# A change to a kernel

A Trainium2 kernel in raw Bass. Each change is traced through the code before it is run; then its result is given, and at the end why.

## The inputs

From the reference program:

~~~python
D_MODEL = 2048
BATCH = 1
SEQ = 256
DEPTH = 1
DEC_BATCH = 8
DEC_SEQ = 8
PAST_LEN = 2048
PAGE_SIZE = 128
HEAD_DIM = 128
FOX_HEADS = 8
FOX_WIDTH = FOX_HEADS * HEAD_DIM
NSA_HEADS = 8
NSA_KV_GROUPS = 2
HEADS_PER_GROUP = NSA_HEADS // NSA_KV_GROUPS
NSA_WIDTH = NSA_HEADS * HEAD_DIM
KV_WIDTH = NSA_KV_GROUPS * HEAD_DIM
N_NSA_BRANCHES = 3
N_MIXERS = 2
CMP_BLOCK = 32
CMP_STRIDE = 16
SEL_BLOCK = 64
N_SELECT = 16
N_LOCAL_SEL = 2
WINDOW = 512
N_GROUPS = 4
EXPERTS_PER_GROUP = 8
N_EXPERTS = N_GROUPS * EXPERTS_PER_GROUP
TOP_K_IN_GROUP = 2
D_FF_EXPERT = 256
ROPE_THETA = 10000.0
NORM_EPS = 1e-6
Q_BLOCK = 128
SEL_Q_BLOCK = 32
POOL_NUM = 5
POOL_DEN = 4
NEG_INF = -1e30
FORCE_SCORE = 1e9
IN_SIZES = (FOX_WIDTH, FOX_WIDTH, FOX_WIDTH, FOX_HEADS, NSA_WIDTH, KV_WIDTH, KV_WIDTH, KV_WIDTH, KV_WIDTH, KV_WIDTH, KV_WIDTH, NSA_HEADS * N_NSA_BRANCHES, N_MIXERS * D_MODEL)
IN_COLS = sum(IN_SIZES)
kernel_name = 'fox_nsa_gated_hybrid_hier_moe_step'
F32 = jnp.float32
~~~

The reference program's inputs, by name, type and shape:

~~~text
x_prompt: float32 [1, 256, 2048]
x_sample: float32 [8, 8, 2048]
cache_fox_k: float32 [1, 160, 128, 8, 128]
cache_fox_v: float32 [1, 160, 128, 8, 128]
cache_fox_logf: float32 [1, 160, 128, 8]
cache_cmp_k: float32 [1, 160, 128, 2, 128]
cache_cmp_v: float32 [1, 160, 128, 2, 128]
cache_slc_k: float32 [1, 160, 128, 2, 128]
cache_slc_v: float32 [1, 160, 128, 2, 128]
cache_win_k: float32 [1, 8, 512, 2, 128]
cache_win_v: float32 [1, 8, 512, 2, 128]
page_table: int32 [8, 16]
norm_mix: float32 [1, 2048]
w_in: float32 [1, 2048, 9760]
fox_f_bias: float32 [1, 8]
fox_q_norm: float32 [1, 128]
fox_k_norm: float32 [1, 128]
nsa_q_norm: float32 [1, 128]
nsa_k_norm: float32 [1, 128]
cmp_pos_k: float32 [1, 32, 128]
cmp_w1_k: float32 [1, 4096, 128]
cmp_w2_k: float32 [1, 128, 128]
cmp_pos_v: float32 [1, 32, 128]
cmp_w1_v: float32 [1, 4096, 128]
cmp_w2_v: float32 [1, 128, 128]
nsa_gate_bias: float32 [1, 24]
w_up_fox: float32 [1, 1024, 2048]
w_up_nsa: float32 [1, 1024, 2048]
w_out: float32 [1, 2048, 2048]
norm_ffn: float32 [1, 2048]
w_router_group: float32 [1, 2048, 4]
b_router_group: float32 [1, 4]
w_router_expert: float32 [1, 2048, 32]
b_router_expert: float32 [1, 32]
w_gate_e: float32 [1, 32, 2048, 256]
w_up_e: float32 [1, 32, 2048, 256]
w_down_e: float32 [1, 32, 256, 2048]
~~~

## The kernel

This version passes the check below. Parts that the changes do not touch are left out, as marked.

~~~python
from contextlib import ExitStack
import numpy as np
import concourse.bass as bass
from concourse import mybir
FP32 = mybir.dt.float32
I32 = mybir.dt.int32
ALU = mybir.AluOpType
ACT = mybir.ActivationFunctionType
AX = mybir.AxisListType
P = 128
DM = 2048
KD = DM // P
TP, NB, NT = 256, 8, 8
TS = NB * NT
T = TP + TS
FH, G, R = 8, 2, 4
H = G * R
PAGES, PAST = 16, 2048
NPHYS = 160
WIN = 512
CBLK, CSTR, SELB, NSEL = 32, 16, 64, 16
NC_S = (PAST + NT - CBLK) // CSTR + 1
NC_P = (TP - CBLK) // CSTR + 1
# ... lines 24 to 37 left out
C_LAYOUT = [("ident", P), ("ones", P), ("rot", P), ("tri", P), ("pageoff", P), ("cos", T), ("sin", T),
            ("causal", 384), ("cmpmask", 2 * NC_P), ("cmpvis", 2 * NC_P),
            ("newtri", TS), ("ofseq", TS), ("cover", NSB), ("before", NSB * NSB),
            ("blockof", PAGES * P), ("row_of", P), ("row_win", P), ("row_new", NT), ("row_rep", 32)]
C_AT = {}
# ... lines 43 to 48 left out
P_LAYOUT = [("norm_mix", KD), ("norm_ffn", KD), ("gain", NQK), ("smallbias", 1), ("pos_k", CBLK), ("pos_v", CBLK),
            ("w2_k", P), ("w2_v", P)]
P_AT = {}
_at = 0
for _name, _n in P_LAYOUT:
    P_AT[_name] = (_at, _n)
    _at += _n
P_COLS = _at
class Chain:
    def __init__(self, eng, sem):
        self.eng, self.sem, self.n = eng, sem, 0
    def __call__(self, ins):
        ins.then_inc(self.sem, 1)
        self.n = self.n + 1
        self.eng.wait_ge(self.sem, self.n)
# ... lines 64 to 67 left out
class Pieces:
    def __init__(self, region):
        self.region, self.at = region, 0
    def __call__(self, *shape):
        n = int(np.prod(shape[1:]))
        assert self.at + n <= self.region.shape[1], "the region is full"
        ap = self.region[0:shape[0], self.at:self.at + n]
        self.at += n
# ... lines 76 to 80 left out
class Mem:
    def __init__(self, nc, ctx, mixer):
        def keep(name, *shape, dt=FP32):
            return ctx.enter_context(nc.sbuf_tensor(name, list(shape), dt))
        def sb(name, *shape, dt=FP32):
            return mixer.enter_context(nc.sbuf_tensor(name, list(shape), dt))
        def sem(name):
            return ctx.enter_context(nc.semaphore(name))
        self.cst = keep("cst", P, C_KEEP)
        self.par = keep("par", P, P_COLS)
# ... lines 91 to 107 left out
        self.selmask_all = sb("selmask", P, PAGES * P)
        self.blockof = self.selmask_all[0:NSB, :]
        self.ncum = sb("ncum", P, NB, PAGES, FH)
        self.posc = sb("posc", P, 2)
# ... lines 112 to 122 left out
        self.rows_in = sem("decode_rows_in")
# ... lines 124 to 130 left out
        self.pages = sb("pages", 1, NB * PAGES, dt=I32)
# ... lines 132 to 134 left out
        self.w1_again = (a[:, extra:extra + CBLK * P],
# ... lines 136 to 141 left out
        self.c_in, self.lf_in = sem("c_in"), sem("lf_in")
        self.gw_in = [sem(f"gw_in{s}") for s in range(3)]
        self.bank = ctx.enter_context(nc.psum_tensor("bank", [P, 8, 512], FP32))
        self.small_in = sem("small_in")
# ... lines 146 to 149 left out
    def c(self, name, rows=P):
        at, n = C_AT[name]
        return self.cst[0:rows, at:at + n]
    def p(self, name):
        at, n = P_AT[name]
        return self.par[:, at:at + n]
def compress_stage(nc, m, a):
    with ExitStack() as ctx:
        def sem(name):
            return ctx.enter_context(nc.semaphore(name))
        NU = NB
        HALF = CBLK // 2
        rows = [x[:, 0:8192].rearrange("p (c i e n) -> p c i e n", c=2 * PAGES, i=HALF, e=2)
                for x in (m.flat, m.zt[:, :, :].rearrange("p j t -> p (j t)"))]
        vtf = m.vt[:, :, :, :].rearrange("p a b c -> p (a b c)")
        ahead = vtf[:, 0:HALF * 256].rearrange("p (i c n) -> p i c n", i=HALF, c=2 * PAGES)
        room = Pieces(m.selmask_all)
        hid, low = room(P, 2, 512), room(P, 256)
# ... lines 168 to 173 stand in the diff
        pos_done, pre_done, ahead_read = sem("pos_done"), sem("pre_done"), sem("ahead_read")
        act_ready, out_done, out_kept = sem("act_ready"), sem("out_done"), sem("out_kept")
        dve_step, sum_ready, w_sum_ready, diff_ready = (
            sem("dve_step"), sem("sum_ready"), sem("w_sum_ready"), sem("diff_ready"))
        sqx_ready, norm_done, rs_ready = sem("sqx_ready"), sem("norm_done"), sem("rs_ready")
# ... lines 179 to 187 stand in the diff
                    eng.wait_ge(pre_done, u - 1)
                eng.dma_start(rows[u % 2][:, e * PAGES + pg, :, :, :].rearrange("p i e n -> p (i e n)"),
                              a["cmp_kv"][bass.ds(v, 1), kv, :, :].rearrange("o p n -> (o p) n")
                              ).then_inc(rows_in[u % 2], 16)
        @block.sync
        def _(sp):
            sp.dma_start(m.pages[:, :], a["pages"]).then_inc(m.small_in, 16)
            sp.dma_start(m.cst[:, :], a["consts"][:, 0:C_KEEP]).then_inc(m.small_in, 16)
            sp.dma_start(m.par[:, :], a["params"]).then_inc(m.small_in, 16)
            sp.dma_start(m.wring[:, 0:2, :].rearrange("p s n -> p (s n)"), a["w1_k"]).then_inc(m.w1_in[0], 16)
            sp.wait_ge(m.small_in, 48)
            load(sp, 0, 0)
            sp.dma_start(m.wring[:, 2:4, :].rearrange("p s n -> p (s n)"), a["w1_v"]).then_inc(m.w1_in[1], 16)
            load(sp, 1, 0)
            for c in range(4):
                sp.dma_start(m.ut[:, 4 * c:4 * c + 4, :], a["x_t"][:, 4 * c:4 * c + 4, :]).then_inc(m.small_in, 16)
            for u in range(2, NU):
                load(sp, u, 0)
# ... lines 206 to 224 stand in the diff
                    nc.tensor.matmul(m.bank[:, 4, :], m.p("w2_k"), hid[:, 0, :], start=True, stop=True).then_inc(out_done, 1)
                else:
                    for e in range(2):
                        for g in range(G):
                            at = (2 * g + e) * P
                            last = nc.tensor.matmul(m.bank[0:NC_S, 5, (2 * e + g) * P:(2 * e + g + 1) * P],
                                                    hid[:, 1, at:at + NC_S], m.p("w2_v"), start=True, stop=True)
                    last.then_inc(out_done, 1)
            def chain(out, w, src):
                for l in range(HALF):
                    last = nc.tensor.matmul(out, w[:, l, :], src[l], start=(l == 0), stop=(l == HALF - 1))
                return last
            position(0)
# ... lines 238 to 244 stand in the diff
                if u == 0:
                    position(1)
                if u >= 2:
                    second(u - 2)
# ... lines 249 to 254 stand in the diff
                if u - 1 in NORM_AT:
                    r = NORM_AT[u - 1]
                    pe.wait_ge(sqx_ready, r + 1)
                    for k in range(4):
# ... lines 259 to 262 left out
            second(NU - 1)
        @block.scalar
        def _(act):
            act.wait_ge(m.small_in, 48)
            load(act, 0, 1)
# ... lines 268 to 279 stand in the diff
                    r = NORM_AT[u]
                    act.wait_ge(m.small_in, 112)
                    if r >= 2:
                        act.wait_ge(norm_done, r - 1)
                    nc.scalar.activation(sqx[r % 2], m.ut[:, 4 * r:4 * r + 4, :], ACT.Square).then_inc(sqx_ready, 1)
                if u == 6:
                    act.wait_ge(norm_done, 4)
                    act.wait_ge(w_sum_ready, 2)
                    nc.scalar.activation(rs, m.bank[:, 7, 0:T], ACT.Sqrt, bias=m.eps[:, :], scale=1.0 / DM
                                         ).then_inc(rs_ready, 1)
        @block.vector
        def _(dve):
            step = Chain(dve, dve_step)
            def weights(kv):
                dve.wait_ge(m.w1_in[kv], 16)
                nc.vector.tensor_tensor(w_sum[kv], w1[kv][:, 0:HALF, :], w1[kv][:, HALF:CBLK, :], ALU.add
# ... lines 296 to 302 stand in the diff
                odd = r[:, :, :, 1, :].rearrange("p c i (g j) -> p c i g j", g=G)
                even = r[:, :, :, 0, :].rearrange("p c i (g j) -> p c i g j", g=G)
                for g in range(G):
                    nc.vector.tensor_tensor(out[:, :, :, g, 0:3], even[:, :, :, g, 1:4], odd[:, :, :, g, 0:3], ALU.subtract)
                for e in range(2):
                    c = slice(e * PAGES, e * PAGES + PAGES - 1)
                    nxt = slice(e * PAGES + 1, e * PAGES + PAGES)
# ... lines 310 to 314 left out
            def sums(u):
# ... lines 316 to 320 left out
                out = hid[:, s, :].rearrange("p (g c j e) -> p c g j e", g=G, c=2 * PAGES, e=2)
                mine = low.rearrange("p (c g j) -> p c g j", c=2 * PAGES, g=G)
                for e, part in ((0, m.bank[:, s, 256:512]), (1, m.bank[:, 2 + s, 0:256])):
                    last = nc.vector.tensor_tensor(out[:, :, :, :, e], part.rearrange("p (c g j) -> p c g j", c=2 * PAGES, g=G),
                                                   mine, ALU.add)
                last.then_inc(sum_ready, 1)
            def keep(u):
                pair, kv = u // 2, u % 2
                dve.wait_ge(out_done, u + 1)
                if kv == 0:
# ... lines 331 to 339 left out
            for u in range(NU):
# ... lines 341 to 347 left out
                if u == 7:
                    dve.wait_ge(rs_ready, 1)
                    nc.vector.reciprocal(rs, rs).then_inc(rs_ready, 1)
                    dve.wait_ge(rs_ready, 2)
                    for k in range(KD):
                        nc.vector.scalar_tensor_tensor(out=m.ut[:, k, :], in0=m.ut[:, k, :],
                                                       scalar=m.p("norm_mix")[:, k:k + 1], in1=rs, op0=ALU.mult, op1=ALU.mult)
# ... lines 355 to 357 left out
def project_stage(nc, m, a):
    with ExitStack() as ctx:
        def sem(name):
            return ctx.enter_context(nc.semaphore(name))
# ... lines 362 to 368 left out
        w1 = [[w1k[:, l * P:(l + 1) * P] for l in range(CBLK)],
              [w1v0[:, l * P:(l + 1) * P] if l < 20 else w1v1[:, (l - 20) * P:(l - 19) * P] for l in range(CBLK)]]
# ... lines 371 to 387 left out
        block = ctx.enter_context(nc.Block())
        @block.sync
        def _(sp):
            for s in range(2, SLOTS):
                sp.dma_start(m.wring[:, s, :], a["w_proj"][s, :, :]).then_inc(m.w_in[s], 16)
            sp.dma_start(wsmall, a["w_small"].rearrange("p (k c) -> p k c", k=KD)).then_inc(csw_in, 16)
            at = C_AT["cos"][0]
            sp.dma_start(cs, a["consts"][:, at:at + 2 * T].rearrange("p (a t) -> p a t", a=2)).then_inc(csw_in, 16)
            def rings(first, end):
                with sp.Fori(first, end) as i:
                    for s in range(SLOTS):
                        sp.wait_ge(z_done, i * SLOTS + s - SLOTS + 1)
                        sp.dma_start(m.wring[:, s, :], a["w_proj"][bass.ds(i * SLOTS + s, 1), :, :].rearrange(
                            "o p n -> (o p) n")).then_inc(m.w_in[s], 16)
            rings(1, 4)
            sp.wait_ge(small_done, 1)
            sp.dma_start(w1k, a["w1_k"]).then_inc(m.w1_in[0], 16)
            sp.dma_start(w1v0, a["w1_v"][:, 0:20 * P]).then_inc(m.w1_in[1], 16)
            sp.dma_start(w1v1, a["w1_v"][:, 20 * P:CBLK * P]).then_inc(m.w1_in[1], 16)
            rings(4, 6)
            extra0, extra1 = C_AT["causal"][0], C_AT["blockof"][0]
            sp.dma_start(m.cc, a["consts"][:, extra0:extra1]).then_inc(m.c_in, 16)
            rings(6, NW // SLOTS)
            sp.wait_ge(small_ready, 2)
            sp.dma_start(a["logf"], m.small[0:FH, :]).then_inc(m.stores, 16)
            for s in range(3):
                sp.wait_ge(z_done, NW - SLOTS + s + 1)
                sp.dma_start(m.wring[:, s, :], a["w_gate"][s, :, :]).then_inc(m.gw_in[s], 16)
# ... lines 416 to 425 stand in the diff
                               ).then_inc(m.lf_in, 16)
        @block.tensor
        def _(pe):
            def product(n, s):
                pe.wait_ge(m.w_in[s], n * 4 - 4 * s + 16 * (base[s] + 1) if not isinstance(n, int)
# ... lines 431 to 437 left out
            for n in range(NW + 1):
# ... lines 439 to 446 left out
                if n == NQK + 1:
                    pe.wait_ge(small_ready, 2)
                    for t in range(2):
                        nc.tensor.transpose(m.bank[:, 7, t * 24:(t + 1) * 24], m.small[32:56, t * P:(t + 1) * P],
                                            m.c("ident")[32:56, 32:56]).then_inc(gate_tr, 1)
                    for c in range(3):
                        pe.wait_ge(gate_kept, c + 1)
                        for h in range(8):
                            row = 32 + c * 8 + h
                            last = nc.tensor.matmul(m.bank[:, 7, h * TS:(h + 1) * TS],
                                                    m.c("ident")[32:56, row:row + 1].broadcast_to([24, P]),
# ... lines 458 to 477 left out
                if n == PRE_AT:
# ... lines 479 to 483 left out
                    for kv in range(2):
                        src = (m.ckt, m.cvt)[kv]
                        for s in range(8):
                            for c in range(4):
                                l = 8 * c + s
                                at = l % CSTR * 2 * CSTR + l // CSTR
                                w = 32 if l < CBLK - 1 else CW
                                last = nc.tensor.matmul(m.bank[32 * c:32 * c + w, 7, kv * P:(kv + 1) * P],
                                                        src[:, at:at + w], w1[kv][l], start=(s == 0), stop=(s == 7))
                    last.then_inc(pre_pe, 1)
                if n == HSUM_AT:
                    pe.wait_ge(pre_act, PART_READY)
                    for kv in range(2):
                        for c in range(4):
                            last = nc.tensor.matmul(m.bank[:, 7, 256 + 32 * kv:256 + 32 * kv + CW],
                                                    m.part[:, kv * P:(kv + 1) * P], m.c("ident")[:, 32 * c:32 * c + CW],
# ... lines 500 to 508 left out
                if n > NQK:
# ... lines 510 to 513 left out
                    for t in range(3):
                        w = P if t < 2 else TS
                        last = nc.tensor.transpose(m.bank[0:w, 6, t * P:(t + 1) * P], vf[:, v % 2, t * P:t * P + w],
                                                   m.c("ident"))
                    last.then_inc(vtr_done, 1)
        @block.scalar
        def _(act):
            def keep(n, s, out):
                act.wait_ge(z_done, n + 1)
                return nc.scalar.activation(out, m.bank[:, 2 + s % 2, 0:T], ACT.Copy)
            for n in range(NW):
# ... lines 525 to 532 left out
                if n == HSUM_AT:
                    act.wait_ge(pre_pe, PRE_DONE)
                    nc.scalar.activation(m.part, m.bank[:, 7, 0:256], ACT.Copy).then_inc(pre_act, 1)
                if n == GELU_AT:
                    act.wait_ge(pre_pe, HSUM_DONE)
                    for kv in range(2):
                        last = nc.scalar.activation(m.hidp[:, kv, :], m.bank[:, 7, 256 + 32 * kv:256 + 32 * kv + CW],
                                                    ACT.Gelu_apprx_tanh, bias=m.posc[:, kv:kv + 1])
# ... lines 541 to 551 left out
                else:
# ... lines 553 to 555 left out
                    if CV <= v < CV + G:
                        act.wait_ge(z_done, n + 1)
                        nc.scalar.activation(by_offset(m.cvt, v - CV),
                                             m.bank[:, 2 + n % 2, 0:TP].rearrange("p (j l) -> p l j", l=CSTR), ACT.Copy
# ... lines 560 to 569 left out
        @block.vector
        def _(dve):
# ... lines 572 to 635 left out
def prompt_stage(nc, m, a):
    with ExitStack() as ctx:
        def sem(name):
            return ctx.enter_context(nc.semaphore(name))
# ... lines 640 to 646 left out
        def c(name, rows=P):
            at, n = C_AT[name]
            return cc[0:rows, at - extra0:at - extra0 + n]
# ... lines 650 to 666 left out
        c_in, lf_in = m.c_in, m.lf_in
        pe_s, ds, acs = sem("tensor_step"), sem("vector_step"), sem("scalar_step")
# ... lines 669 to 671 left out
        ident, ones = m.c("ident"), m.c("ones")
# ... lines 673 to 679 left out
        block = ctx.enter_context(nc.Block())
        @block.sync
        def _(sp):
            for dst, name in ((m.row_of, "row_of"), (m.row_win, "row_win"), (m.row_new, "row_new"), (m.row_rep, "row_rep")):
                at, n = C_AT[name]
                sp.dma_start(dst, a["consts"][0:dst.shape[0], at:at + n]).then_inc(m.rows_in, 16)
# ... lines 686 to 700 left out
            for i in range(4):
                number = sp.value_load(m.pages[0:1, i:i + 1], min_val=0, max_val=NPHYS - 1)
                sp.dma_start(m.ring[0][:, i, :], a["kv_k"][bass.ds(number, 1), :, :].rearrange("o p n -> (o p) n")
# ... lines 704 to 711 left out
        @block.tensor
        def _(pe):
# ... lines 714 to 729 left out
            pe.wait_ge(m.small_in, 48)
            for t in range(3):
                w = P if t < 2 else TS
                last = nc.tensor.transpose(m.bank[0:w, 0, t * FH:(t + 1) * FH], m.small[0:FH, t * P:t * P + w],
                                           ident[0:FH, 0:FH])
            done(last)
            pe.wait_ge(ds, V_QSAMPLE)
# ... lines 737 to 742 left out
            pe.wait_ge(ds, V_LFTOK)
# ... lines 744 to 747 left out
            pe.wait_ge(ds, V_PROBS)
            for t in range(4):
                last = nc.tensor.transpose(m.bank[0:NC_S, 0, t * P:(t + 1) * P], pcs[:, t, :], ident)
            done(last)
            fill(FILL["pct"])
            pe.wait_ge(ds, V_PCT)
# ... lines 754 to 759 left out
            pe.wait_ge(ds, V_SEL)
            done(nc.tensor.transpose(m.bank[0:NSB, 2, 0:P], rank, ident))
# ... lines 762 to 765 left out
            pe.wait_ge(ds, V_PAGESUM)
# ... lines 767 to 769 left out
            for h in range(FH):
                if h < 2:
                    pe.wait_ge(ds, V_NCN)
                else:
                    pe.wait_ge(acs, h - 1)
                done(nc.tensor.transpose(m.bank[:, (4, 0)[h % 2], 0:P], lf_v[:, :, h], ident))
                fill(FILL["past"][h])
                pe.wait_ge(acs, h + 1)
                if h >= 2:
                    pe.wait_ge(ds, V_PAST + h - 2)
# ... lines 780 to 782 left out
            pe.wait_ge(ds, V_PAST + FH - 1)
            for u in range(NU + 2):
                fill(FILL["unit"][3 * u])
                if u < NU:
# ... lines 787 to 795 left out
                    else:
                        k = m.zt[:, {"fox": FK + h, "slc": SK + h // R, "win": WK + h // R}[kind], :]
                        for t in range(2):
# ... lines 799 to 801 left out
                            if kind == "fox":
                                last = nc.tensor.matmul(out, ident[0:FH, h:h + 1].broadcast_to([FH, P]),
# ... lines 804 to 806 left out
                if 1 <= u <= NU:
# ... lines 808 to 812 left out
                    if kind == "cmp":
                        for t in range(2):
                            last = nc.tensor.transpose(m.bank[0:NC_P, 2 + v % 2, t * P:(t + 1) * P],
                                                       sm[:, v % 2, t * NC_P:(t + 1) * NC_P], ident)
                    else:
                        for t in range(3):
                            last = nc.tensor.transpose(m.bank[:, 2 + v % 2, t * P:(t + 1) * P],
                                                       sm[:, v % 2, (0, P, 2 * P)[t]:(0, P, 2 * P)[t] + P], ident)
# ... lines 821 to 848 left out
        @block.scalar
        def _(act):
            act.wait_ge(ds, V_SHIFT)
            nc.scalar.activation(pcs, pcs, ACT.Exp, scale=SCALE).then_inc(exp_done, 1)
            kept = 0
            def keep(upto):
                nonlocal kept
                while kept < upto:
# ... lines 857 to 859 left out
                    nc.scalar.activation(raw[:, kept % 2, :], m.bank[:, 6 + kept % 2, 0:T], ACT.Copy).then_inc(g_kept, 1)
                    kept += 1
            for h in range(FH):
# ... lines 863 to 866 left out
                nc.scalar.activation(lft[:, h % 2, :], m.bank[:, (4, 0)[h % 2], 0:P], ACT.Copy).then_inc(acs, 1)
            for u in range(NU + 2):
# ... lines 869 to 879 left out
                if 1 <= u <= NU:
# ... lines 881 to 885 left out
                    rows, w = (NC_P, TP) if kind == "cmp" else (P, 384)
                    nc.scalar.activation(pt[0:rows, v % 2, 0:w], m.bank[0:rows, 2 + v % 2, 0:w], ACT.Copy
                                         ).then_inc(pt_ready, 1)
                if u >= 2:
                    v = u - 2
                    kind, h = units[v]
                    if kind in ("fox", "win"):
                        act.wait_ge(pv_done, v + 1)
                        dst = m.zt[:, FQ + h, 0:TP] if kind == "fox" else m.onsa[:, h, 0:TP]
                        nc.scalar.activation(dst, m.bank[:, 4 if kind == "fox" else 5, 0:TP], ACT.Copy
                                             ).then_inc(o_kept, 1)
            keep(NP)
        @block.vector
        def _(dve):
            step = Chain(dve, ds)
# ... lines 901 to 928 left out
            step(nc.vector.tensor_tensor(pair[1], pair[1], c("before"), ALU.mult))
# ... lines 930 to 939 left out
            step(last)
            dve.wait_ge(pe_s, E_CMPO)
            gbv = m.gb[:, :, :].rearrange("p (h n) (b t) -> p h n b t", n=3, t=NT)
            onv = m.onsa[:, :, TP:T].rearrange("p h (b t) -> p h b t", t=NT)
            cmo = m.bank[:, 3, :].rearrange("p (b h t) -> p h b t", b=NB, t=NT)
# ... lines 945 to 951 stand in the diff
            dve.wait_ge(pe_s, E_CUMN)
            step(nc.vector.tensor_scalar(m.ncn, m.bank[0:FH, 2, P:P + TS], -1.0, None, ALU.mult))
            for h in range(FH):
                dve.wait_ge(pe_s, E_PAST + 2 * h + 1)
                step(nc.vector.tensor_scalar(m.ncum[:, :, :, h], m.bank[:, (5, 1)[h % 2], 0:P].rearrange(
# ... lines 957 to 999 left out
def decode_stage(nc, m, a):
    with ExitStack() as ctx:
        def sem(name):
            return ctx.enter_context(nc.semaphore(name))
# ... lines 1004 to 1007 left out
        pt, ptw, ptn = in_arena(P, PAGES, P), in_arena(P, 4, P), in_arena(P, 2, P)
        wk = m.flat[:, 8192 + 4 * PW:KVS * 1024].rearrange("p (q n) -> p q n", q=4)
        wv, qp = in_wring(P, 4, G * P), in_wring(P, 2, 4 * 96)
        pm, pw, pn = in_vt(P, PAGES * P), in_vt(P, 512), in_vt(P, 2, TS)
# ... lines 1012 to 1014 left out
        ident = m.c("ident")
# ... lines 1016 to 1022 left out
        block = ctx.enter_context(nc.Block())
        @block.sync
        def _(sp):
            def load_set(b, kv, q):
                n = 8 * b + 4 * (kv == "v") + q
                if n >= SETS:
                    sp.wait_ge(set_used, n - SETS + 1)
                for i in range(4):
                    at = b * PAGES + 4 * q + i
                    number = sp.value_load(m.pages[0:1, at:at + 1], min_val=0, max_val=NPHYS - 1)
                    sp.dma_start(ring[n % SETS][:, i, :], a["kv_" + kv][bass.ds(number, 1), :, :].rearrange(
# ... lines 1034 to 1046 left out
            at = C_AT["blockof"][0]
            sp.dma_start(m.blockof, a["consts"][0:NSB, at:at + PAGES * P]).then_inc(m.rows_in, 16)
# ... lines 1049 to 1071 left out
        @block.tensor
        def _(pe):
            for b in range(NB):
                last = nc.tensor.transpose(m.bank[:, b // 4, (b % 4) * P:(b % 4 + 1) * P],
                                           m.ncum[:, b, :, :].rearrange("p g h -> p (g h)"), ident)
# ... lines 1077 to 1090 left out
            def rows(j, n=32):
                return slice(32 * j, 32 * j + n)
            def scores(b, q):
# ... lines 1094 to 1098 left out
                for e in range(3):
                    for j in range(4):
                        h = 2 * j + e if e < 2 else FH + j // 2
                        nc.tensor.matmul(m.bank[rows(j), q, :], qp[:, b % 2, 96 * j + 32 * e:96 * j + 32 * e + 32],
                                         k[:, :, h * P:(h + 1) * P], start=(e == 0), stop=False)
                for i in range(4):
                    for j in range(4):
                        at = ((4 * q + i) * FH + 2 * j) * NT
                        nc.tensor.matmul(m.bank[rows(j, 16), q, i * P:(i + 1) * P], spread[:, at:at + 16],
                                         m.ncum[:, b, :, :].rearrange("p g h -> p (g h)"), start=False, stop=False)
                if b == 0 and q == 0:
                    pe.wait_ge(m.rows_in, 80)
                for j in range(4):
                    last = nc.tensor.matmul(m.bank[rows(j), q, :], m.maskq[:, b, j, :], m.blockof[:, q * 512:(q + 1) * 512],
                                            start=False, stop=True)
                last.then_inc(set_used, 1)
            def new_scores(b):
# ... lines 1116 to 1118 left out
                for e in range(3):
                    for j in range(4):
                        kt = FK + 2 * j + e if e < 2 else SK + j // 2
                        nc.tensor.matmul(m.bank[rows(j), 4, 0:NT], qp[:, b % 2, 96 * j + 32 * e:96 * j + 32 * e + 32],
                                         m.zt[:, kt, cols], start=(e == 0), stop=False)
                for j in range(4):
                    nc.tensor.matmul(m.bank[rows(j, 16), 4, 0:NT], spread[0:FH, 16 * j:16 * j + 16],
                                     m.ncn[:, b * NT:(b + 1) * NT], start=False, stop=False)
                for j in range(4):
                    nc.tensor.matmul(m.bank[rows(j), 4, 0:NT], m.row_rep, m.row_new, start=False, stop=True)
                for j in range(4):
                    nc.tensor.matmul(m.bank[rows(j), 4, NT:2 * NT], qp[:, b % 2, 96 * j + 64:96 * j + 96],
                                     m.zt[:, WK + j // 2, cols], start=True, stop=False)
                for j in range(4):
                    last = nc.tensor.matmul(m.bank[rows(j), 4, NT:2 * NT], m.row_rep, m.row_new, start=False, stop=True)
                last.then_inc(new_done, 1)
            def win_scores(b):
                pe.wait_ge(win_in, 32 * (b + 1))
                for j in range(4):
                    nc.tensor.matmul(m.bank[rows(j), 5, :], qp[:, b % 2, 96 * j + 64:96 * j + 96],
                                     wk[:, :, (j // 2) * P:(j // 2 + 1) * P], start=True, stop=False)
                for j in range(4):
                    last = nc.tensor.matmul(m.bank[rows(j), 5, 0:P], m.row_rep, m.row_win, start=False, stop=True)
# ... lines 1142 to 1152 left out
            def turn(b):
                for q in range(4):
                    pe.wait_ge(exp_done, 8 * b + q + 1)
                    for i in range(4):
                        last = nc.tensor.transpose(m.bank[:, q, i * P:(i + 1) * P],
                                                   pm[:, (4 * q + i) * P:(4 * q + i + 1) * P], ident)
                    last.then_inc(tr_done, 1)
                pe.wait_ge(exp_done, 8 * b + 8)
                for x in range(2):
                    last = nc.tensor.transpose(m.bank[0:TS, 4, (x + 1) * P:(x + 2) * P], pn[:, x, :], ident)
                last.then_inc(tr_done, 1)
                for i in range(4):
                    last = nc.tensor.transpose(m.bank[:, 5, i * P:(i + 1) * P], pw[:, i * P:(i + 1) * P], ident)
                last.then_inc(tr_done, 1)
            def values(b):
                if b:
                    pe.wait_ge(out_kept, b)
                for pg in range(PAGES):
                    q = pg // 4
                    n = 8 * b + 4 + q
                    if pg % 4 == 0:
                        pe.wait_ge(set_in[n % SETS], 64 * (n // SETS + 1))
                        pe.wait_ge(pt_ready, 4 * b + q + 1)
                    v = ring[n % SETS][:, pg % 4, :]
                    for j in range(4):
                        nc.tensor.matmul(m.bank[rows(j), 6, 0:2 * P], pt[:, pg, rows(j)], v[:, 256 * j:256 * j + 256],
                                         start=(pg == 0), stop=False)
                    for j in range(4):
                        at = (FH + j // 2) * P
                        last = nc.tensor.matmul(m.bank[rows(j), 6, 2 * P:3 * P], pt[:, pg, rows(j)], v[:, at:at + P],
                                                start=False, stop=False)
                    if pg % 4 == 3:
# ... lines 1185 to 1188 left out
                for j in range(4):
                    nc.tensor.matmul(m.bank[rows(j), 6, 0:2 * P], ptn[0:TS, 0, rows(j)],
                                     m.vt[0:TS, 2, FV + 2 * j:FV + 2 * j + 2, :].rearrange("p h d -> p (h d)"),
                                     start=False, stop=False)
                for j in range(4):
                    nc.tensor.matmul(m.bank[rows(j), 6, 2 * P:3 * P], ptn[0:TS, 0, rows(j)], m.vt[0:TS, 2, SV + j // 2, :],
                                     start=False, stop=False)
                for i in range(4):
                    for j in range(4):
                        g = j // 2
                        nc.tensor.matmul(m.bank[rows(j), 6, 3 * P:4 * P], ptw[:, i, rows(j)], wv[:, i, g * P:(g + 1) * P],
                                         start=False, stop=False)
                for j in range(4):
                    last = nc.tensor.matmul(m.bank[rows(j), 6, 3 * P:4 * P], ptn[0:TS, 1, rows(j)],
# ... lines 1203 to 1221 left out
        def _(act):
            for b in range(NB):
                act.wait_ge(nm_ready, b + 1)
                for q in range(4):
                    nc.scalar.activation(pm[:, q * 512:(q + 1) * 512], m.bank[:, q, :], ACT.Exp, bias=nm[:, 0:1],
                                         accum_out=ls[:, q:q + 1]).then_inc(exp_done, 1)
                act.wait_ge(pn_clear, b + 1)
                nc.scalar.activation(pn[:, 0, b * NT:(b + 1) * NT], m.bank[:, 4, 0:NT], ACT.Exp, bias=nm[:, 0:1],
                                     accum_out=ls[:, 4:5]).then_inc(exp_done, 1)
                nc.scalar.activation(pn[:, 1, b * NT:(b + 1) * NT], m.bank[:, 4, NT:2 * NT], ACT.Exp, bias=nm[:, 1:2],
                                     accum_out=ls[:, 5:6]).then_inc(exp_done, 1)
                nc.scalar.activation(pw, m.bank[:, 5, :], ACT.Exp, bias=nm[:, 1:2], accum_out=ls[:, 6:7]
                                     ).then_inc(exp_done, 2)
                act.wait_ge(tr_done, 6 * b + 5)
                nc.scalar.activation(ptn[0:TS, :, :], m.bank[0:TS, 4, P:3 * P].rearrange("p (x n) -> p x n", x=2), ACT.Copy
                                     ).then_inc(ptw_ready, 1)
                act.wait_ge(tr_done, 6 * b + 6)
                nc.scalar.activation(ptw, m.bank[:, 5, :].rearrange("p (i n) -> p i n", i=4), ACT.Copy
                                     ).then_inc(ptw_ready, 1)
                act.wait_ge(pv_done, b + 1)
                nc.scalar.activation(osb, m.bank[:, 6, :], ACT.Copy).then_inc(o_ready, 1)
        @block.vector
        def _(dve):
# ... lines 1245 to 1281 left out
            nc.vector.tensor_copy(spread.rearrange("p (n t) -> p n t", t=NT), bc(ident, NT)).then_inc(cum_ready, 1)
# ... lines 1283 to 1324 left out
def merge_stage(nc, m, a):
    with ExitStack() as ctx:
        pieces = Pieces(m.tail)
        def sem(name):
            return ctx.enter_context(nc.semaphore(name))
# ... lines 1330 to 1342 left out
        block = ctx.enter_context(nc.Block())
        @block.sync
        def _(sp):
            def load_gates(i):
                for s in range(2):
                    sp.wait_ge(m.g_out[s], 16 * GJ * (i + 1))
                sp.dma_start(gates[:, i % 2, :, :], a["gates"][GJ * i:GJ * i + GJ, :, :].rearrange("j p n -> p j n")
                             ).then_inc(g_in[i % 2], 16)
            for i in range(2):
                load_gates(i)
            sp.dma_start(m.flat[:, KD * T:2 * KD * T], a["x_tok"]).then_inc(x_in, 16)
            sp.dma_start(a["slot_token"], a["no_token"]).then_inc(tok_in, 16)
            for n in range(SLOTS, NW):
                sp.wait_ge(tile_done, n - SLOTS + 1)
                sp.dma_start(m.wring[:, n % SLOTS, :], a["w_merge"][n, :, :]).then_inc(m.w_in[n % SLOTS], 16)
                if n in (2 * GJ, 3 * GJ):
                    sp.wait_ge(sig_ready, n - GJ)
                    load_gates(n // GJ)
            sp.wait_ge(tok_in, 16)
        @block.tensor
        def _(pe):
# ... lines 1364 to 1398 left out
        def _(act):
            for j in range(KD):
                act.wait_ge(g_in[j // GJ % 2], 16 * (j // (2 * GJ) + 1))
                if j >= 2:
                    act.wait_ge(mix_ready, j - 1)
                nc.scalar.activation(sg[:, j % 2, :], gates[:, j // GJ % 2, j % GJ, :], ACT.Sigmoid).then_inc(sig_ready, 1)
            for half in range(2):
                for b in range(2):
                    act.wait_ge(h_ready, 5 * half + 2 * b + 2)
                    nc.scalar.activation(junk.rearrange("p (c n) -> p c n", c=2),
                                         h01[:, b, :].rearrange("p (c q n) -> p c q n", c=2, q=2)[:, :, half, :], ACT.Square,
                                         accum_out=m.ss[:, b, half:half + 1]).then_inc(ss_ready, 1)
                    act.wait_ge(ss_ready, 3 * half + b + 1)
                act.wait_ge(h_ready, 5 * half + 5)
                nc.scalar.activation(junk[:, 0:512], h2[:, half, :], ACT.Square,
                                     accum_out=m.ss[:, 2, half:half + 1]).then_inc(ss_ready, 1)
                act.wait_ge(ss_ready, 3 * half + 3)
        @block.vector
        def _(dve):
            for j in range(KD):
                bk = 2 * (j % 2)
                dve.wait_ge(sig_ready, j + 1)
                dve.wait_ge(tile_done, j + 1)
                nc.vector.tensor_tensor(pa, m.bank[:, bk, 0:T], sg[:, j % 2, 0:T], ALU.mult)
                nc.vector.tensor_tensor(pb, m.bank[:, bk + 1, 0:T], sg[:, j % 2, T:2 * T], ALU.mult).then_inc(dve_step, 1)
                dve.wait_ge(dve_step, j + 1)
                nc.vector.tensor_tensor(mix[:, j, :], pa, pb, ALU.add).then_inc(mix_ready, 1)
                dve.wait_ge(mix_ready, j + 1)
            dve.wait_ge(x_in, 16)
            for half in range(2):
                dve.wait_ge(tile_done, KD + 8 * half + 8)
                for b in range(2):
                    for c in range(2):
                        hv = h01[:, b, c * 1024 + half * 512:c * 1024 + (half + 1) * 512]
                        nc.vector.tensor_tensor(hv, hv, m.bank[:, OB[half][2 * b + c], :], ALU.add).then_inc(h_ready, 1)
                hv = h2[:, half, :]
                nc.vector.tensor_tensor(hv, hv, m.bank[:, OB[half][4], :], ALU.add).then_inc(h_ready, 1)
# ... lines 1436 to 1446 left out
E_AT = {}
# ... lines 1448 to 1460 left out
class ExpertMem:
    def __init__(self, nc, ctx, m):
        def sb(name, *shape, dt=FP32):
            return ctx.enter_context(nc.sbuf_tensor(name, list(shape), dt))
        def sem(name):
            return ctx.enter_context(nc.semaphore(name))
# ... lines 1467 to 1484 left out
        at = P_AT["w2_k"][0]
        self.hid = m.par[:, at:at + 256].rearrange("p (s n) -> p s n", s=2)
        self.gu_in = [[sem(f"gu_in{s}_{c}") for c in range(4)] for s in range(2)]
# ... lines 1488 to 1495 left out
def route_stage(nc, m, e, a):
    with ExitStack() as ctx:
        pieces = Pieces(m.tail)
        def sem(name):
            return ctx.enter_context(nc.semaphore(name))
# ... lines 1501 to 1506 left out
        rs = pieces(P, 3)
# ... lines 1508 to 1516 left out
        def c(name, rows=P):
            at, n = E_AT[name]
            return ec[0:rows, at:at + n]
# ... lines 1520 to 1527 left out
        block = ctx.enter_context(nc.Block())
        @block.sync
        def _(sp):
            sp.dma_start(wr[:, :, :], a["w_router"].rearrange("p (k c) -> p k c", k=KD)).then_inc(r_in, 16)
            sp.dma_start(br[:, :], a["b_router"].broadcast_to([P, NG + NE])).then_inc(r_in, 16)
            sp.dma_start(ec[:, :], a["e_consts"]).then_inc(r_in, 16)
            sp.dma_start(e.token_id[:, :], a["token_id"]).then_inc(r_in, 16)
            at, n = E_AT["stack"]
            sp.dma_start(e.stack[:, :], a["e_consts"][:, at:at + n]).then_inc(moved, 16)
            for n in range(2):
                load_base(sp, e, a, n)
        @block.gpsimd
        def _(pool):
            pool.wait_ge(r_in, 64)
            pool.wait_ge(slots_ready, 1)
            for b in range(3):
                rows = P if b < 2 else TS
                for idx in (e.hi_at, e.lo_at):
                    pool.indirect_dma_start(out=a["slot_token"],
                                            out_offset=bass.IndirectOffsetOnAxis(ap=idx[0:rows, b:b + 1], axis=0),
                                            in_=e.token_id[0:rows, b:b + 1], in_offset=None).then_inc(table, 16)
            pool.wait_ge(table, 96)
            pool.dma_start(e.tok_at[:, :], a["slot_token"].rearrange("(g p) o -> p (g o)", p=P),
                           allow_slow_non_contiguous=True).then_inc(table, 16)
            pool.wait_ge(table, 112)
        @block.scalar
        def _(act):
            act.wait_ge(dve_step, 1)
            nc.scalar.activation(rs[:, 0:2], rs[:, 0:2], ACT.Sqrt, bias=m.eps[:, :], scale=1.0 / DM).then_inc(rs_ready, 1)
# ... lines 1557 to 1584 left out
            nc.scalar.activation(lgt[:, T:3 * P], m.bank[0:NG + NE, 5, TP:T], ACT.Copy).then_inc(lgt_ready, 1)
# ... lines 1586 to 1591 left out
        def _(pe):
            for n in range(NTR):
                if n == 4:
                    pe.wait_ge(r_in, 64)
                    pe.wait_ge(dve_step, 1)
                    nc.tensor.matmul(m.bank[:, 0, 0:1], c("fold"), rs[:, 2:3], start=True, stop=True).then_inc(fold_done, 1)
# ... lines 1598 to 1603 left out
                    last = nc.tensor.transpose(m.bank[:, 1 + n % 4, j * P:(j + 1) * P], src, m.c("ident"))
# ... lines 1605 to 1629 left out
        def _(dve):
# ... lines 1631 to 1637 left out
            for n in range(1, NTR, 2):
                if n == 5:
                    dve.wait_ge(fold_done, 1)
                    nc.vector.tensor_copy(rs[:, 2:3], m.bank[:, 0, 0:1]).then_inc(rs_ready, 1)
# ... lines 1642 to 1749 left out
def experts_stage(nc, m, e, a):
    with ExitStack() as ctx:
        def sem(name):
            return ctx.enter_context(nc.semaphore(name))
# ... lines 1754 to 1766 left out
        block = ctx.enter_context(nc.Block())
        @block.sync
        def _(sp):
            def load_gu(n):
                for c in range(4):
                    if c < 3:
                        sp.wait_ge(gu_free, 3 * (n - 2) + c + 1)
                    else:
                        sp.wait_ge(gu_done, AT["base", n - 2] + 1)
                    sp.dma_start(e.wgu[:, n % 2, 4 * c:4 * c + 4, :].rearrange("p k n -> p (k n)"),
                                 a["w_gu"][n * P:(n + 1) * P, c * DM:(c + 1) * DM]).then_inc(e.gu_in[n % 2][c], 16)
            def load_dn(n):
                sp.wait_ge(dn_done, AT["base", n - 2] + 1)
                sp.dma_start(e.wdn[:, n % 2, :, :].rearrange("p f n -> p (f n)"), a["w_dn"][n * P:(n + 1) * P, :]
                             ).then_inc(e.dn_in[n % 2], 16)
            for n in range(2, NE + 2):
                if n < NE:
                    load_gu(n)
                if n >= 4:
                    load_dn(n - 2)
            sp.wait_ge(gu_done, NTILE)
            sp.dma_start(hb, a["h_kept"]).then_inc(last_moved, 16)
            for b in range(3):
                sp.wait_ge(add_step, 2 * b + 2)
                cols = slice(b * DM, (b + 1) * DM if b < 2 else KD * T)
                sp.dma_start(a["y_tok"][:, cols], hb[:, cols]).then_inc(m.stores, 16)
            sp.wait_ge(m.stores, 9 * 16)
        @block.gpsimd
        def _(pool):
# ... lines 1796 to 1837 left out
            for b in range(3):
                for j in range(2):
                    idx = (e.hi_at, e.lo_at)[j][:, b:b + 1] if b < 2 else (e.hi2_at, e.lo2_at)[j][:, :]
                    src = a["y_slot"] if b < 2 else a["y_slot"].rearrange("r (c n) -> (r c) n", c=2)
                    pool.indirect_dma_start(out=got[b][j], out_offset=None, in_=src,
                                            in_offset=bass.IndirectOffsetOnAxis(ap=idx, axis=0)).then_inc(back_in[b], 16)
        @block.tensor
        def _(pe):
# ... lines 1846 to 1919 left out
        def _(act):
            for i in range(NTILE):
                act.wait_ge(gu_done, i + 1)
                if i >= 1:
                    act.wait_ge(st_done, i)
                nc.scalar.activation(e.part, m.bank[:, i % 2, :], ACT.Copy).then_inc(part_ready, 1)
                act.wait_ge(st_done, i + 1)
                if i >= 2:
                    act.wait_ge(hid_ready, i - 1)
                nc.scalar.activation(e.sg[:, i % 2, :], m.bank[:, 4 + i % 2, 0:2 * TW], ACT.Silu
                                     ).then_inc(silu_ready, 1)
            for j in range(NTILE - 2, NTILE):
                act.wait_ge(y_ready, j + 1)
                act.dma_start(a["y_slot"][TILE_OF[j] * TW:(TILE_OF[j] + 1) * TW, :].rearrange(
                    "t (j n) -> j t n", j=4), e.yt[j % NY]).then_inc(last_moved, 16)
        @block.vector
        def _(dve):
# ... lines 1937 to 1991 left out
def shape_constants():
# ... lines 1993 to 2004 left out
    pos = np.concatenate([np.arange(TP), PAST + np.arange(TS) % NT]).astype(np.float32)
# ... lines 2006 to 2056 left out
def kernel(**inputs):
# ... lines 2058 to 2062 left out
    at = np.concatenate([[0], np.cumsum(sizes)])
# ... lines 2064 to 2151 left out
~~~

## The check

Each version is built for the chip and then run in the instruction-level simulator with its race detector on. The run must end, and the outputs must be finite and agree with the reference within bounds. A version can fail by a data race, a semaphore race, a deadlock, NaN or inf, wrong values, a read of memory that it has not written, or a refusal by the build. The simulator fills memory that was never written with NaN and refuses most reads of bytes that still belong to an earlier tile.

## Change 1, to the kernel above

~~~diff
--- before.py
+++ after.py
@@ -168,6 +168,8 @@
         in_onsa = Pieces(m.onsa[:, :, :].rearrange("p h t -> p (h t)"))
         w_sum = [in_onsa(P, HALF, P), m.flat[:, 12288:12288 + HALF * P].rearrange("p (l f) -> p l f", f=P)]
         rs = in_onsa(P, T)
+        pos_part = rs[:, 0:2 * P]
+        POS_READY = 3
         sqx = [m.gb[:, :, :].rearrange("p c t -> p (c t)")[:, 0:4 * T].rearrange("p (k t) -> p k t", k=4),
                m.snew_all[:, 0:4 * T].rearrange("p (k t) -> p k t", k=4)]
         rows_in = [sem(f"rows_in{s}") for s in range(2)]
@@ -179,9 +181,11 @@
         w1 = [m.wring[:, 2 * kv:2 * kv + 2, :].rearrange("p s (l f) -> p (s l) f", f=P) for kv in range(2)]
         NORM_AT = {2 + r: r for r in range(4)}
         block = ctx.enter_context(nc.Block())
+        MINE = 5
+        POOL_IN = 16 * 2 * MINE
         def load(eng, u, e):
             pair, kv = u // 2, u % 2
-            for pg in range(PAGES):
+            for pg in range(PAGES - MINE if u < 2 else PAGES):
                 v = eng.value_load(m.pages[0:1, (2 * pair + e) * PAGES + pg:(2 * pair + e) * PAGES + pg + 1], min_val=0,
                                    max_val=NPHYS - 1)
                 if pg == 0 and u >= 2:
@@ -206,19 +210,44 @@
             sp.wait_ge(pre_done, NU - 1)
             for s in range(2):
                 sp.dma_start(m.wring[:, s, :], a["w_proj"][s, :, :]).then_inc(m.w_in[s], 16)
+        def rows_arrived(eng, u):
+            eng.wait_ge(rows_in[u % 2], 512 * (u // 2 + 1) - POOL_IN)
+            if u < 2:
+                eng.wait_ge(m.lf_in, POOL_IN * (u + 1))
+        @block.gpsimd
+        def _(pool):
+            pool.wait_ge(m.small_in, 48)
+            for u in range(2):
+                if u:
+                    pool.wait_ge(m.lf_in, POOL_IN)
+                for e in range(2):
+                    for pg in range(PAGES - MINE, PAGES):
+                        v = pool.value_load(m.pages[0:1, e * PAGES + pg:e * PAGES + pg + 1], min_val=0, max_val=NPHYS - 1)
+                        pool.dma_start(rows[u][:, e * PAGES + pg, :, :, :].rearrange("p i e n -> p (i e n)"),
+                                       a["cmp_kv"][bass.ds(v, 1), u, :, :].rearrange("o p n -> (o p) n")
+                                       ).then_inc(m.lf_in, 16)
         @block.tensor
         def _(pe):
             pe.wait_ge(m.small_in, 48)
             def position(kv):
                 pe.wait_ge(m.w1_in[kv], 16)
-                pos = m.p(("pos_k", "pos_v")[kv])
-                for l in range(CBLK):
-                    last = nc.tensor.matmul(m.bank[:, 6 + kv, 0:1], w1[kv][:, l, :], pos[:, l:l + 1],
-                                            start=(l == 0), stop=(l == CBLK - 1))
+                at = P_AT[("pos_k", "pos_v")[kv]][0]
+                for i in range(CBLK // 4):
+                    for c in range(4):
+                        l = CBLK // 4 * c + i
+                        last = nc.tensor.matmul(m.bank[32 * c:32 * c + 32, 6 + kv, 0:P], m.par[:, at + l:at + l + 32],
+                                                w1[kv][:, l, :], start=(i == 0), stop=(i == CBLK // 4 - 1))
+                last.then_inc(pos_done, 1)
+            def position_sums():
+                for kv in range(2):
+                    pe.wait_ge(act_ready, kv + 1)
+                    for c in range(4):
+                        last = nc.tensor.matmul(m.bank[:, 6, P + kv:P + kv + 1], pos_part[:, kv * P:(kv + 1) * P],
+                                                m.c("ident")[:, 32 * c:32 * c + 1], start=(c == 0), stop=(c == 3))
                 last.then_inc(pos_done, 1)
             def second(u):
                 pair, kv = u // 2, u % 2
-                pe.wait_ge(act_ready, 2 + u + 1)
+                pe.wait_ge(act_ready, POS_READY + u + 1)
                 if u >= 2:
                     pe.wait_ge(out_kept, u - 1)
                 if kv == 0:
@@ -238,7 +267,7 @@
             for u in range(NU):
                 kv, s = u % 2, u % 2
                 pe.wait_ge(w_sum_ready, kv + 1)
-                pe.wait_ge(rows_in[s], 512 * (u // 2 + 1))
+                rows_arrived(pe, u)
                 if u >= 2:
                     pe.wait_ge(sum_ready, u - 1)
                 chain(m.bank[:, s, 0:256], w_sum[kv], [rows[s][:, :, l, 1, :] for l in range(HALF)])
@@ -249,6 +278,8 @@
                 pe.wait_ge(diff_ready, 2 * u + 1)
                 chain(m.bank[:, 2 + s, 0:256], w1[kv][:, HALF:CBLK, :], [ahead[:, l, :, :] for l in range(HALF)]
                       ).then_inc(ahead_read, 1)
+                if u == 0:
+                    position_sums()
                 pe.wait_ge(diff_ready, 2 * u + 2)
                 chain(m.bank[:, s, 256:512], w1[kv][:, 0:HALF, :], [rows[s][:, :, l, 0, :] for l in range(HALF)]
                       ).then_inc(pre_done, 1)
@@ -268,12 +299,14 @@
             load(act, 1, 1)
             for kv in range(2):
                 act.wait_ge(pos_done, kv + 1)
-                nc.scalar.activation(m.posc[:, kv:kv + 1], m.bank[:, 6 + kv, 0:1], ACT.Copy).then_inc(act_ready, 1)
+                nc.scalar.activation(pos_part[:, kv * P:(kv + 1) * P], m.bank[:, 6 + kv, 0:P], ACT.Copy).then_inc(act_ready, 1)
+            act.wait_ge(pos_done, 3)
+            nc.scalar.activation(m.posc[:, :], m.bank[:, 6, P:P + 2], ACT.Copy).then_inc(act_ready, 1)
             for u in range(NU):
                 if u + 2 < NU:
                     load(act, u + 2, 1)
                 act.wait_ge(sum_ready, u + 1)
-                act.wait_ge(act_ready, 2)
+                act.wait_ge(act_ready, POS_READY)
                 nc.scalar.activation(hid[:, u % 2, :], hid[:, u % 2, :], ACT.Gelu_apprx_tanh,
                                      bias=m.posc[:, u % 2:u % 2 + 1]).then_inc(act_ready, 1)
                 if u in NORM_AT:
@@ -296,7 +329,7 @@
                                         ).then_inc(w_sum_ready, 1)
             def differences(u):
                 r = rows[u % 2]
-                dve.wait_ge(rows_in[u % 2], 512 * (u // 2 + 1))
+                rows_arrived(dve, u)
                 if u:
                     dve.wait_ge(ahead_read, u)
                 out = ahead.rearrange("p i c (g j) -> p c i g j", g=G)
@@ -416,10 +449,10 @@
         @block.gpsimd
         def _(pool):
             pool.dma_start(m.pages_col[:, :], a["pages_col"]).then_inc(m.lf_in, 16)
-            pool.wait_ge(m.lf_in, 16)
+            pool.wait_ge(m.lf_in, 2 * 160 + 16)
             pool.indirect_dma_start(out=m.arow[:, :], out_offset=None, in_=a["logf_pool"],
                                     in_offset=bass.IndirectOffsetOnAxis(ap=m.pages_col[:, :], axis=0)).then_inc(m.lf_in, 16)
-            pool.wait_ge(m.lf_in, 32)
+            pool.wait_ge(m.lf_in, 2 * 160 + 32)
             for name in ("win_k", "win_v"):
                 pool.dma_start(a["o_" + name].rearrange("b (c e) -> b c e", e=1024),
                                a["old_" + name][:, NT * G * P:WIN * G * P].rearrange("b (c e) -> b c e", e=1024)
@@ -945,7 +978,7 @@
             for h in range(H):
                 last = nc.vector.tensor_tensor(onv[:, h, :, :], cmo[:, h, :, :], gbv[:, h, 0, :, :], ALU.mult)
             step(last)
-            dve.wait_ge(lf_in, 32)
+            dve.wait_ge(lf_in, 2 * 160 + 32)
             step(nc.vector.tensor_reduce(psum_pg, arow[:, :].rearrange("p (k h) -> p h k", h=FH), AX.X, ALU.add))
             dve.wait_ge(pe_s, E_CUMP)
             nc.vector.tensor_scalar(ncs[0:FH, :], m.bank[0:FH, 1, 0:TP], -(float(P) ** 0.5), None, ALU.mult)
~~~

### Trace

1. The diff, hunk by hunk.
 - `pos_part` is columns 0:256 of `rs`, in `m.onsa`; `POS_READY = 3`.
 - `load` skips the last `MINE = 5` pages for u < 2; `POOL_IN` = 160.
 - `rows_arrived` waits on `rows_in` and, for u < 2, on `m.lf_in`. A new gpsimd body loads the skipped pages and increments `m.lf_in`.
 - `position` now writes four 32-partition strips of bank 6 or 7, columns 0:128. `position_sums` writes bank 6, columns 128 and 129. `second` waits with base 3.
 - PE and DVE call `rows_arrived`. `position_sums` stands in trip u = 0.
 - ACT copies two parts, then posc. The Gelu wait becomes 3.
 - The `m.lf_in` waits 16, 32 and 32 become 336, 352 and 352.

2. Do the page loads add up? For u = 0, SP loads e = 0 pages 0..10 and ACT loads e = 1 pages 0..10. That is 22 DMAs and 352 on `rows_in[0]`; the wait is 512 - 160 = 352. Pool loads pages 11..15 for both e, 10 DMAs, 160 on `m.lf_in`; the wait is `POOL_IN * 1`. For u = 1 the values are 352 on `rows_in[1]` and 320. For u = 2 all 32 pages return: 352 + 512 = 864 = 1024 - 160. For u = 7 the total is 352 + 3*512 = 1888 = 2048 - 160. Each count is the full total of what has been issued on that semaphore up to and including that unit.

3. Can another unit's increments meet a wait? Pool executes `pool.wait_ge(m.lf_in, POOL_IN)` before its u = 1 DMAs, so 160 can come only from unit 0. On `rows_in[0]`, unit 2 is issued after `eng.wait_ge(pre_done, u - 1)`, here 1. PE makes that increment after its own 352 and 160 waits. The Trainium skill's DMA page warns of two in-flight DMAs sharing one semaphore; here every threshold in `rows_arrived` is the sum of all issued up to and including its unit, and the next unit's DMAs on that semaphore are issued only after that full count is reached.

4. Do the Pool DMAs hit the right bytes? Destination `rows[u][:, e * PAGES + pg]` and source `a["cmp_kv"][bass.ds(v, 1), u, :, :]` match `load` with pair = 0 and kv = u. The number is read from `m.pages` at e*16 + pg after `small_in` reaches 48. The other four `small_in` DMAs come after SP's own wait for 48, so the 48 covers pages, consts and params. Both sides hold 16*2*8 = 256 elements per partition, and the copy is plain with no cast, legal for Pool.

5. Is the later overwrite of these pages ordered? Unit 2 rewrites `rows[0]` after pre_done 1. That increment follows PE's waits on both semaphores and `diff_ready` 2, so the Pool writes, the DVE reads and the PE reads precede it.

6. Does the new position product still compute the same vector? In strip c, stationary `m.par[:, at + l:at + l + 32]` is K = 128, M = 32, and moving `w1[kv][:, l, :]` is N = 128. Row 32c of the output is the sum over l = 8c..8c+7 of pos[:, l] against w1[l]. For c = 0, l = 0..7; for c = 3, l = 24..31. All 32 are covered once. The other 31 rows are by-products.

7. Are those by-products initialised and finite? The highest column is at + 31 + 31 = at + 62. For `pos_k` that falls in `pos_v`. For `pos_v` (32 wide) it falls in `w2_k`, 128 wide. All of `par` arrives by DMA before small_in 48, so they are finite. The selector columns of ident multiply them by 0. Four strips fill all 128 partitions, so the ACT copy of `bank[:, 6 + kv, 0:P]` reads only written words.

8. Do the start flags clear a partial sum? The strips interleave in one bank, each starting at i = 0. The Trainium skill's PSUM page gives the zero region as bank times the quadrants written, and groups in different quadrants are independent. Strip c touches only quadrant c. The output starts 0, 32, 64 and 96 are legal column tiles, all with one row tile. Matmuls complete in program order, so `last.then_inc(pos_done, 1)` covers all strips.

9. The sums: `pos_part[:, kv * P:(kv + 1) * P]` is K = 128, M = 128, and ident column 32c selects row 32c. The four terms accumulate into column 128 + kv. The kv = 1 start clears the bank's bits, but the kv = 0 group has its four terms already and column 128 keeps its data. The bank 6 part was read by ACT before act_ready 1, on which PE waits. During the kv = 0 sums ACT may read bank 7, a different bank.

10. Deadlock in that exchange? PE: position(0) gives pos_done 1; position(1) in trip 0 stands before the sums and gives 2. ACT has only unblocked loads first (u = 0 and 1 skip the pre_done wait), then copies to act_ready 1 and 2. PE then sums and makes pos_done 3; ACT copies posc and makes act_ready 3. ACT's first wait on `sum_ready` comes after that. No cycle.

11. The Gelu of unit u makes act_ready 3 + u + 1, the value `second(u)` awaits: 4 for u = 0, 11 for u = 7. The Gelu reads `m.posc` after `act.wait_ge(act_ready, POS_READY)`. Whether unseen DVE lines wait on act_ready is not shown.

12. Does `pos_part` clash with other uses of `m.onsa`? w_sum[0] takes columns 0..2047 and rs 2048..2367 of 2560. `pos_part` lies inside rs. The sqrt into rs at u = 6 follows ACT's wait for pos_done 3, so PE has finished reading. The next writer of bank 7 is the norm sum; it waits for `sqx_ready`, raised by ACT after the part copies and the act_ready 3 wait. Bank 6 is not written later by printed lines of this stage.

13. `m.lf_in` across stages: it stands at 320 after both units, which PE and DVE have waited for. pages_col makes 336 and the gather 352, each awaited by Pool before its next DMA. The two window stores raise it only after 352, so DVE's wait for 352 covers the gather. A further wait on this semaphore in left-out lines would not be shifted; none is printed.

14. Weighing: counts, quadrants, bank reuse and the handshake all close. The riskiest new access is the Pool write into `rows[u]`; it is closed by `eng.wait_ge(m.lf_in, POOL_IN * (u + 1))`, called by both PE and DVE. The residual risk is an unseen wait on lf_in or act_ready. The forecast is a pass.

Verdict before the run: it passes the check (chance of passing: 85 in 100).

### Result

The version passed the check. It also gave the right result on a Trainium2 chip.

## Why change 1 passed

A near version failed with a semaphore race:

~~~text
SemaphoreRace: PE (I-2183) waits for semaphore $109 lf_in >= 160, which can be met by Pool (I-1857) (incremented it to 16), Pool (I-1871) (incremented it to 32), Pool (I-1885) (incremented it to 48), Pool (I-1899) (incremented it to 64), Pool (I-1913) (incremented it to 80), Pool (I-1927) (incremented it to 96), Pool (I-1941) (incremented it to 112), Pool (I-1955) (incremented it to 128), Pool (I-1969) (incremented it to 144), Pool (I-1983) (incremented it to 160) and also by Pool (I-1955) (incremented it to 128), Pool (I-1969) (incremented it to 144), Pool (I-1983) (incremented it to 160), Pool (I-1999) (incremented it to 176), Pool (I-2015) (incremented it to 192), Pool (I-2031) (increment [cut]
~~~

From that version to this one:

~~~diff
--- before.py
+++ after.py
@@ -219,4 +219,6 @@
             pool.wait_ge(m.small_in, 48)
             for u in range(2):
+                if u:
+                    pool.wait_ge(m.lf_in, POOL_IN)
                 for e in range(2):
                     for pg in range(PAGES - MINE, PAGES):
~~~

The easiest place to break is `m.lf_in`, which counts the Pool loads of both units. PE and DVE wait in `rows_arrived` for `POOL_IN * (u + 1)`: 160 for unit 0, 320 for unit 1. Each unit has 2 * 5 = 10 DMAs of 16, so 160 means unit 0 has landed only if no increment of unit 1 can come before those ten. `if u:` with `pool.wait_ge(m.lf_in, POOL_IN)` ensures that: Pool issues unit 1 after all ten increments. For unit 1, 320 is the full total.

The near version lacks exactly those two lines. Its message names PE's wait for `lf_in >= 160`, met by Pool's I-1857 to I-1983, but also by a set that includes I-1999, I-2015 and I-2031 before the message is cut; these are increments past 160, which belong to unit 1. PE could then read `rows[0]` before one of unit 0's pages had landed.

The deciding rule is in the message and in the Trainium skill's DMA page: DMAs in flight on one semaphore can fill each other's count. The skill reports stale reads on trn2 from this; no chip run of the near version is shown. `rows_in` is kept right by its own gate, `eng.wait_ge(pre_done, u - 1)`: 352 of 22 DMAs is everything issued before unit 2.

The trace in hindsight. The forecast was right. Step 3 decided it: it quotes the Pool wait that keeps unit 1's increments away from 160 and cites the skill's warning. The recounts hold: 22 * 16 = 352, 352 + 512 = 864, 352 + 3 * 512 = 1888, 320 + 16 = 336, 336 + 16 = 352, and 3 + 7 + 1 = 11.

Steps 11 and 12 rested partly on left-out lines: other waits on `act_ready`, and the norm sum's write to bank 7. Step 13 left open an unseen wait on `lf_in`. The pass settles these doubts as far as the check reaches, and the right result on the chip agrees with it.

To carry over. When DMAs of successive units are moved to a semaphore they share, check that the issuing engine waits for one unit's full count, or for the waits on that count to have passed, before it issues the next, and that every later threshold on that semaphore is raised by the added total.
